# A change to a kernel

A Trainium2 kernel in raw Bass. Each change is traced through the code before it is run; then its result is given, and at the end why.

## The inputs

From the reference program:

~~~python
D_MODEL = 1024
BATCH = 1
SEQ = 256
DEPTH = 2
GRID_W = 64
CTX_LEN = 256
HEAD_DIM = 64
Q_BLOCK = 128
ROPE_THETA = 10000.0
EPS = 1e-6
M_INIT = -1e30
M_HEADS = 4
M_HEAD_DIM = 128
M_WIDTH = M_HEADS * M_HEAD_DIM
M_CHUNK = 128
CONV_K = 3
G_HEADS = 8
G_KV_HEADS = 2
W_HEADS = 8
W_KV_HEADS = 2
WINDOW = 128
N_HEADS = 8
NB_ROWS = 8
NB_COLS = 16
N_BRANCH = 4
BRANCH_WIDTH = 512
N_EXPERTS = 32
N_GROUPS = 4
EXPERTS_PER_GROUP = N_EXPERTS // N_GROUPS
TOP_K = 2
D_EXPERT = 512
MOE_BLOCK = 128
PROJ_WIDTHS = (M_WIDTH, M_WIDTH, M_WIDTH, M_WIDTH, 4 * M_HEADS,
               G_HEADS * HEAD_DIM, G_KV_HEADS * HEAD_DIM, G_KV_HEADS * HEAD_DIM,
               W_HEADS * HEAD_DIM, W_KV_HEADS * HEAD_DIM, W_KV_HEADS * HEAD_DIM,
               N_HEADS * HEAD_DIM, N_HEADS * HEAD_DIM, N_HEADS * HEAD_DIM,
               N_BRANCH * D_MODEL)
N_PROJ = sum(PROJ_WIDTHS)
kernel_name = 'hybrid_mlstm_gqa_swa_natten_moe_dit_block'
_drawn_inputs = setup_inputs
def setup_inputs(seed: int = 0) -> dict:
    key = jax.random.key(seed)
    ks = jax.random.split(key, 32)
    f32 = jnp.float32
    L, D = DEPTH, D_MODEL
    def nrm(k, shape, scale):
        return jax.random.normal(k, shape, f32) * scale
    gate_base = jnp.array([-1.0, 3.0], f32).reshape(1, 1, 2, 1)
    return {
        'x': nrm(ks[0], (BATCH, SEQ, D), 1.0),
        'c': nrm(ks[1], (BATCH, D), 1.0),
        'ctx': nrm(ks[2], (BATCH, CTX_LEN, D), 1.0),
        'c_ctx': nrm(ks[3], (D,), 1.0),
        'w_mod': nrm(ks[4], (L, D, 6 * D), 0.5 * D ** -0.5),
        'b_mod': nrm(ks[5], (L, 6 * D), 0.02),
        'norm1_g': 1.0 + nrm(ks[6], (L, D), 0.05),
        'norm2_g': 1.0 + nrm(ks[7], (L, D), 0.05),
        'w_in': nrm(ks[8], (L, D, N_PROJ), D ** -0.5),
        'm_conv_w': nrm(ks[9], (L, CONV_K, 2 * M_WIDTH), CONV_K ** -0.5),
        'm_conv_b': nrm(ks[10], (L, 2 * M_WIDTH), 0.02),
        'm_gate_b': gate_base + nrm(ks[11], (L, 2, 2, M_HEADS), 0.2),
        'm_norm_g': 1.0 + nrm(ks[12], (L, M_WIDTH), 0.05),
        'g_qnorm': 1.0 + nrm(ks[13], (L, HEAD_DIM), 0.05),
        'g_knorm': 1.0 + nrm(ks[14], (L, HEAD_DIM), 0.05),
        'w_sink': nrm(ks[15], (L, W_HEADS), 0.5),
        'n_rel_bias': nrm(ks[16], (L, N_HEADS, 2 * NB_ROWS - 1, 2 * NB_COLS - 1), 0.5),
        'w_branch': nrm(ks[17], (L, N_BRANCH, BRANCH_WIDTH, D), BRANCH_WIDTH ** -0.5),
        'w_out': nrm(ks[18], (L, D, D), D ** -0.5),
        'w_router': nrm(ks[19], (D, N_EXPERTS), D ** -0.5),
        'router_bias': nrm(ks[20], (N_EXPERTS,), 0.01),
        'e_gate': nrm(ks[21], (L, N_EXPERTS, D, D_EXPERT), D ** -0.5),
        'e_up': nrm(ks[22], (L, N_EXPERTS, D, D_EXPERT), D ** -0.5),
        'e_down': nrm(ks[23], (L, N_EXPERTS, D_EXPERT, D), D_EXPERT ** -0.5),
        'final_g': 1.0 + nrm(ks[24], (D,), 0.05),
    }
def setup_inputs(seed=0):
    import zlib
    import numpy as np
    out = dict(_drawn_inputs(seed))
    spreads = {}
    factors = {'m_conv_b': 12.215,
     'g_qnorm': 3.029,
     'g_knorm': 2.696,
     'w_sink': 30.399,
     'n_rel_bias': 3.141}
    for name, (base, spread) in spreads.items():
        noise = np.random.default_rng([zlib.crc32(name.encode()), seed]).standard_normal(out[name].shape)
        drawn = base * np.exp(spread * noise) if base else spread * noise
        out[name] = __import__('jax').numpy.asarray(drawn.astype(out[name].dtype))
    for name, factor in factors.items():
        out[name] = (out[name] * factor).astype(out[name].dtype)
    return out
~~~

## The kernel

This version passes the check below. Parts that the changes do not touch are left out, as marked.

~~~python
from contextlib import ExitStack
import numpy as np
import concourse.bass as bass
from concourse import mybir
F32 = mybir.dt.float32
I32 = mybir.dt.int32
U32 = mybir.dt.uint32
ALU = mybir.AluOpType
ACT = mybir.ActivationFunctionType
AX = mybir.AxisListType
P = 128
D = 1024
SEQ = 256
CTX = 256
TOK = SEQ + CTX
L = 2
GRID_W = 64
HD = 64
MD = 128
MH = 4
KT_D = D // P
EXPERTS = 32
GROUPS = 4
PER_GROUP = EXPERTS // GROUPS
DE = 512
EPS = 1e-6
NEG = -1e30
RING = 6
N_SLOT = 3
SLOT = 4096
N_DENSE = 3
HALF = 64
NB_ROWS, NB_COLS = 8, 16
REL_W = 2 * NB_COLS - 1
REL_H = 2 * NB_ROWS - 1
WIDTHS = (("mq", 512), ("mk", 512), ("mv", 512), ("mo", 512), ("mif", 16), ("gq", 512), ("gk", 128), ("gv", 128),
          ("wq", 512), ("wk", 128), ("wv", 128), ("nq", 512), ("nk", 512), ("nv", 512), ("gate", 4096))
COL = {}
_at = 0
for _n, _w in WIDTHS:
# ... lines 41 to 47 stand in the diff
N_TOK = (TOK, SEQ)
N_BLK = tuple(-(-N_TOK[l] // CAP[l]) for l in range(L))
CONST_COLS = {}
_at = 0
for _n, _w in (("ident", P), ("from_here", P), ("up_to_here", P), ("before", P), ("ones", P), ("fwd", 3 * P),
               ("bwd", 3 * P), ("colmask", GRID_W), ("cos", 64), ("sin", 64), ("expert", EXPERTS),
               ("falling", EXPERTS), ("gfalling", GROUPS)):
    CONST_COLS[_n] = (_at, _at + _w)
    _at += _w
N_CONST = _at
def shape_constants():
    c = np.zeros((P, N_CONST), np.float32)
    def put(name, value):
        a, b = CONST_COLS[name]
        c[:, a:b] = value
    p = np.arange(P)[:, None]
    f = np.arange(P)[None, :]
    put("ident", p == f)
    put("from_here", f >= p)
    put("up_to_here", f <= p)
    put("before", p < f)
    put("ones", 1.0)
    zero, full = np.zeros((P, P)), np.full((P, P), NEG)
    put("fwd", np.concatenate([zero, np.where(f <= p, 0.0, NEG), full], 1))
    put("bwd", np.concatenate([full, np.where(f >= p, 0.0, NEG), zero], 1))
    col = np.arange(P) % GRID_W
    start = np.clip(col - NB_COLS // 2, 0, GRID_W - NB_COLS)[:, None]
    k = np.arange(GRID_W)[None, :]
    put("colmask", np.where((k >= start) & (k < start + NB_COLS), 0.0, NEG)[:, ::-1])
    t = np.arange(SEQ)
    n_freq = HD // 4
    inv = np.float32(10000.0) ** (-np.arange(n_freq, dtype=np.float32) / np.float32(n_freq))
    ang = np.concatenate([(t // GRID_W).astype(np.float32)[:, None] * inv,
                          (t % GRID_W).astype(np.float32)[:, None] * inv], 1).astype(np.float32)
    put("cos", np.cos(ang).reshape(2, P, 32).transpose(1, 0, 2).reshape(P, 64))
    put("sin", np.sin(ang).reshape(2, P, 32).transpose(1, 0, 2).reshape(P, 64))
    put("expert", np.arange(EXPERTS))
    put("falling", EXPERTS - np.arange(EXPERTS))
    put("gfalling", GROUPS - np.arange(GROUPS))
    tok = np.stack([np.arange(4)[None, :] * rows(l) + np.arange(P)[:, None] for l in range(L)], 1).astype(np.int32)
    slot = (np.arange(P)[:, None] * EXPERTS + np.arange(EXPERTS)[None, :]).astype(np.int32)
    late = np.concatenate([np.broadcast_to(np.arange(CAP[0], dtype=np.float32), (P, CAP[0])),
                           tok.reshape(P, L * 4).astype(np.float32) + 1.0], 1)
    return np.concatenate([c, late], 1), np.concatenate([tok.reshape(P, L * 4), slot], 1)
BRANCHES = "ABCD"
STAGES = "ADBC"
HOLD = {"A": 2}
TURN_A = 1
MOD_ORDER = (2, 3, 0, 1)
PAIRS = 4
def q_tiles(l):
    return 4 if l < L - 1 else 2
def rows(l):
    return P if l < L - 1 else HALF
def sum_blocks(l, b):
    if b not in "BC":
        return []
    todo = [(l, n) for n in range(4, 12)]
    half = len(todo) // 2
    return todo[:half] if b == "B" else todo[half:]
def sum_index(l, b, j):
    return sum(len(sum_blocks(m, c)) for m in range(l + 1) for c in STAGES
               if m < l or STAGES.index(c) < STAGES.index(b)) + j
def sum_span(l, b, j):
    steps, n = stage_steps(l, b) - 1, len(sum_blocks(l, b))
    return j * steps // n, (j + 1) * steps // n
def sum_list(l, b, j):
    m, n = sum_blocks(l, b)[j]
    return [(k, part) for k in range(KT_D if m < L - 1 else KT_D // 2) for part in range(2)]
def ops_before(l, b, j):
    return sum(len(sum_list(*key)) for key in sum_order()[:sum_index(l, b, j)])
def sum_order():
    return [(l, b, j) for l in range(L) for b in "BC" for j in range(len(sum_blocks(l, b)))]
def prev_sum(at):
    l, b, j = sum_order()[at - 1]
    return l, "sum" + b, j
def sums_at(l, b, i):
    return [j for j in range(len(sum_blocks(l, b))) if sum_span(l, b, j)[1] == i]
def fill_groups(l, b):
    qt = q_tiles(l)
# ... lines 128 to 190 left out
def hybrid_moe_kernel(nc, ins, out):
# ... lines 192 to 194 left out
    with ctx:
# ... lines 196 to 200 left out
        X = sb("X", [P, 4, D])
# ... lines 202 to 224 left out
        HTOK = scr[:, 0:4096].rearrange("p (t n) -> p t n", t=4)
# ... lines 226 to 252 left out
        PB = br(WK, 1024).rearrange("p (b n) -> p b n", b=2)
        PTP = br(WK + 1024, 1024).rearrange("p (b n) -> p b n", b=2)
        EB = br(WK + 2048, 1536).rearrange("p (h n) -> p h n", h=4)
        TMP = br(6144, 512)
# ... lines 257 to 265 left out
        HID = br(3328, 768).rearrange("p (b n) -> p b n", b=2)
        XE = br(6144, 2048).rearrange("p (b n) -> p b n", b=2)
        YS = br(8192, 2048).rearrange("p (b n) -> p b n", b=2)
        XT = br(10240, 768)
        HT2 = br(11008, 256).rearrange("p (c n) -> p c n", c=2)
        SE = br(11264, 384)
        N_LATE = CAP[0] + L * 4
        LATE_C = scr[:, 0:N_LATE]
        HITS = scr[:, N_LATE:N_LATE + 8 * CAP[0]].rearrange("p (k t r) -> p k t r", k=2, t=4)
# ... lines 275 to 310 left out
        low = [ctx.enter_context(nc.psum_tensor(f"bank{i}", [P, 512], F32)) for i in range(4)]
        SP_ = ctx.enter_context(nc.psum_tensor("score_banks", [P, 2, 512], F32))
        PT_ = ctx.enter_context(nc.psum_tensor("turned_banks", [P, 2, 512], F32))
        ps = low + [SP_[:, i, :] for i in range(2)] + [PT_[:, i, :] for i in range(2)]
        h2_dram = [nc.dram_tensor(f"h2_{l}", [4 * rows(l), D], F32, kind="Internal").ap() for l in range(L)]
        mod_dram = [nc.dram_tensor(f"mod_{l}", [2, 6 * D], F32, kind="Internal").ap() for l in range(L)]
        slot_dram = [nc.dram_tensor(f"slot_{l}", [N_BLK[l] * CAP[l] * EXPERTS, 1], I32, kind="Internal").ap()
                     for l in range(L)]
        ys_dram = [nc.dram_tensor(f"ys_{l}", [N_BLK[l] * CAP[l] * EXPERTS, D], F32, kind="Internal").ap()
# ... lines 320 to 447 left out
        for l in range(L):
# ... lines 449 to 475 left out
            def add_value(b):
# ... lines 477 to 479 left out
                else:
                    src = [(slice(s_ * HALF, s_ * HALF + HALF), wb[s_ * 256:s_ * 256 + 256, :].rearrange("(j c) n -> c j n", j=4))
# ... lines 482 to 494 left out
            for b in "BC":
                for j in range(len(sum_blocks(l, b))):
                    m, n = sum_blocks(l, b)[j]
                    first, last = sum_span(l, b, j)
                    for hf in range(2):
# ... lines 500 to 504 left out
                        half_user[hf] = (100 * STAGES.index(b) + first + (last - first) * (hf + 1) / 2,
# ... lines 506 to 544 left out
        def dense_wait(eng, g):
            eng.wait_ge(dense_full, g + 1)
            return ps[g % N_DENSE]
        block = ctx.enter_context(nc.Block())
        @block.sync
        def _(sp):
            sp.dma_start(craw[:, 0, :], ins["c"]).then_inc(c_loaded, 16)
            sp.dma_start(craw[:, 1, :], ins["c_ctx"]).then_inc(c_loaded, 16)
            for l in range(L):
                for at, (dst, src, wait, arrived) in enumerate(blocks[l]):
# ... lines 555 to 557 left out
                    if (l, at) == (0, 2):
                        sp.dma_start(X[0:HALF, :, :], ins["x"][0].rearrange("(t p) d -> p t d", p=HALF)).then_inc(x_loaded, 16)
                        sp.dma_start(X[HALF:P, :, :], ins["ctx"][0].rearrange("(t p) d -> p t d", p=HALF)).then_inc(x_loaded, 16)
# ... lines 561 to 608 left out
            rows_out = out[0].rearrange("(t p) d -> p t d", p=HALF)
            for u in range(2):
                sp.wait_ge(fin_ready, u + 1)
                for h in range(2):
                    t = 2 * h + u
                    sp.dma_start(rows_out[:, t:t + 1, :], HTOK[h * HALF:h * HALF + HALF, u:u + 1, :]).then_inc(out_stored, 16)
            sp.wait_ge(out_stored, 64)
        @block.gpsimd
        def _(pool):
# ... lines 618 to 645 left out
            for l in range(L):
                table = slot_dram[l].rearrange("(b r e) o -> r b (e o)", r=CAP[l], e=EXPERTS)
                for b in range(N_BLK[l]):
                    pool.dma_start(table[:, b, :], empty_i[0:CAP[l], :]).then_inc(slots_cleared, 16)
            for l in range(L):
                PN = rows(l)
# ... lines 652 to 654 left out
                for hh in range(2):
                    if hh:
                        pool.wait_ge(bias_used, l + 1)
                    for half in range(2):
                        for h in range(4):
                            off = ((l * 8 + hh * 4 + h) * REL_H + (4 + 1 - half)) * REL_W + NB_COLS - GRID_W
                            src = bass.AP(rel.tensor, rel.offset + off, [[1, GRID_W], [REL_W, 6], [1, GRID_W]])
                            dst = EB[half * HALF:half * HALF + HALF, h, :].rearrange("p (r c) -> p r c", r=6)
# ... lines 663 to 666 left out
                def store_row(b, j):
# ... lines 668 to 670 left out
                    for s_ in range(2):
                        pool.dma_start(mod_dram[m][s_:s_ + 1, n * 512:n * 512 + 512],
                                       ROW[s_ * HALF:s_ * HALF + 1, :]).then_inc(row_stored, 16)
                    pool.wait_ge(row_stored, 32 * (at + 1))
                if l == 0:
                    pool.wait_ge(consts_loaded, 16)
                    for m in range(L):
                        first = ys_dram[m][0:CAP[m] * EXPERTS, :].rearrange("(a p) d -> p a d", p=P)
                        pool.dma_start(first, consts[:, 0:D].unsqueeze(1).to_broadcast([P, CAP[m] * EXPERTS // P, D])
# ... lines 680 to 685 left out
                for s_ in range(2 if l < L - 1 else 1):
                    rows_ = slice(s_ * HALF, s_ * HALF + HALF)
                    pool.dma_start(MODB[rows_, :], mod_dram[l][s_, 2 * D:5 * D].partition_broadcast(HALF)).then_inc(mod_loaded, 16)
                    if l < L - 1:
                        pool.dma_start(GA2[rows_, :], mod_dram[l][s_, 5 * D:6 * D].partition_broadcast(HALF)).then_inc(mod_loaded, 16)
# ... lines 691 to 701 left out
                cap = CAP[l]
# ... lines 703 to 707 left out
                def scatter(at, j):
                    pool.indirect_dma_start(ys_dram[l], bass.IndirectOffsetOnAxis(at.bitcast(U32), 0), YS[0:cap, j, :], None,
# ... lines 710 to 742 left out
                def fetch_outputs(rows_):
                    if l < L - 1:
                        for t in range(4):
                            for k in range(2):
                                at = dest_i[:, l, 4 * k + t:4 * k + t + 1].bitcast(U32)
                                dst = (XE, YS)[k][:, t, :] if t < 2 else YG[:, 2 * (t - 2) + k, :]
# ... lines 749 to 751 left out
                    for u in range(2):
                        for k in range(2):
                            at = dest2[:, 2 * k + u:2 * k + u + 1].bitcast(U32)
                            pool.indirect_dma_start((XE, YS)[k][:, u, :], None, rows_,
                                                    bass.IndirectOffsetOnAxis(at, 0)).then_inc(yg_full[u], 16)
                pool.wait_ge(dest_ready, l + 1)
                with pool.If(most > cap):
# ... lines 759 to 771 left out
                    with pool.Fori(1, N_BLK[l]) as b:
                        with pool.Fori(0, EXPERTS) as e:
                            have = pool.value_load(cnt_i[0:1, l, bass.ds(e, 1)], min_val=0, max_val=TOK)
                            with pool.If(have > b * cap):
# ... lines 776 to 793 left out
                                for hf in range(2):
                                    part = YS[0:cap, 0:1, hf * 512:hf * 512 + 512]
# ... lines 796 to 803 left out
        def _(act):
# ... lines 805 to 812 left out
            for l in range(L):
                PN = rows(l)
# ... lines 815 to 855 left out
                def pt_evac(a, w):
# ... lines 857 to 860 left out
                    act.activation(dst[:, 0:w], ps[6 + a % 2][:, 0:w], ACT.Copy).then_inc(pt_ready[a % 2], 1)
# ... lines 862 to 901 left out
                for i in range(stage_steps(l, "A")):
                    if i < len(todo):
# ... lines 904 to 907 left out
                        for d in range(2):
# ... lines 909 to 913 left out
                            last = act.activation(guard[:, i % 2, d:d + 1], bb[:, q, 4 * d + h:4 * d + h + 1], ACT.Exp,
                                                  bias=mx[:, i % 2, d, 3:4], scale=-1.0)
                        last.then_inc(w_ready, 1)
# ... lines 917 to 924 left out
                def attention(b, sqrt_at=None):
# ... lines 926 to 934 left out
                    def exponentials(i):
# ... lines 936 to 941 left out
                        for hf in range(2):
                            last = act.activation(PB[:, hf, 0:512 - lo], SP_[:, hf, lo:512], ACT.Exp, bias=nms[:, at + hf:at + hf + 1],
                                                  scale=0.125, accum_out=rsum[:, at + hf:at + hf + 1])
                        last.then_inc(pair_exp, 1)
# ... lines 946 to 990 left out
                cap = CAP[l]
# ... lines 992 to 995 left out
                def gated(n):
                    act.wait_ge(g_full, n)
                    act.wait_ge(hid_ready, n)
                    act.activation(SE[:, 0:hw], ps[2][:, 0:hw], ACT.Silu).then_inc(sg_ready, 1)
# ... lines 1000 to 1003 left out
                with act.If(most > cap):
                    with act.Fori(1, N_BLK[l]) as b:
                        with act.Fori(0, EXPERTS) as e:
                            have = act.value_load(cnt_i[0:1, l, bass.ds(e, 1)], min_val=0, max_val=TOK)
                            with act.If(have > b * cap):
                                n = act.snap(n_ov, min_val=0, max_val=4096)
                                act.wait_ge(ov_g, n + 1)
                                act.activation(SE[:, 0:hw], ps[2][:, 0:hw], ACT.Silu).then_inc(ov_sg, 1)
# ... lines 1012 to 1018 left out
        def _(pe):
            emitted = [0]
            def dense(g, mms):
# ... lines 1022 to 1025 left out
                bank = ps[g % N_DENSE]
# ... lines 1027 to 1046 left out
            for l in range(L):
                PN = rows(l)
                qt = q_tiles(l)
                NQ = qt * P
                def modulation_sum(b, j):
                    pe.wait_ge(acc_ready, sum_index(l, b, j) + 1)
                    both = l < L - 1
                    def mms(bank):
                        for s in range(2):
                            at = s * HALF if both else 0
                            m = pe.matmul(bank[at:at + HALF, :], ones[:, 0:HALF], ACC[:, s, :],
# ... lines 1058 to 1088 left out
                def evacuated(last):
                    for g in range(last - N_DENSE + 1, last + 1):
# ... lines 1091 to 1163 left out
                def pairs(b):
# ... lines 1165 to 1187 left out
                    def values(i):
# ... lines 1189 to 1194 left out
                        for n_, s in enumerate(tiles):
                            for hf in range(2):
                                at = j * P + hf * HD if b == "D" else P + hf * HD
                                v = (V_ if b == "D" else KV)[:, s, at:at + HD]
                                m = pe.matmul(ps[3][hf * HALF:hf * HALF + HALF, 0:P], v, PTP[:, hf, n_ * P:n_ * P + P],
# ... lines 1200 to 1218 left out
                def attention():
# ... lines 1220 to 1222 left out
                    def scores(i):
# ... lines 1224 to 1228 left out
                        bank = ps[4 + a % 2]
                        cols = slice(q * P, q * P + P)
                        pe.matmul(bank[:, lo:512], QT_[:, h, cols], KT_[:, h, lo:512], start=True, stop=True).then_inc(s_full, 1)
                    def turn(i):
# ... lines 1233 to 1239 left out
                        for k in range(nk):
                            m = pe.transpose(ps[6 + a % 2][:, k * P:k * P + P], src[:, k * P:k * P + P], ident)
                        m.then_inc(pt_full, 1)
                    def values(i):
# ... lines 1244 to 1250 left out
                        for n_, s in enumerate(tiles):
                            m = pe.matmul(ps[3][:, 0:MD], src[:, n_ * P:n_ * P + P], V_[:, s, h * MD:(h + 1) * MD],
# ... lines 1253 to 1279 left out
                def out_tile(t):
# ... lines 1281 to 1287 left out
                    else:
                        def mms(bank):
                            for k in range(KT_D):
                                for n in range(2):
                                    m = pe.matmul(bank[n * HALF:n * HALF + HALF, :], MG[:, k, t * HALF:t * HALF + HALF], wo[n][:, k, :],
# ... lines 1293 to 1300 left out
                def score_tile(t):
                    evacuated(G[l, "h2t", 2 * t + 1])
                    def mms(bank):
                        for k in range(KT_D):
                            for h in range(PN // HALF):
                                at = t * PN + h * HALF
                                m = pe.matmul(bank[h * HALF:h * HALF + HALF, 0:EXPERTS], HT[:, k, at:at + HALF], w_router[:, k, :],
                                              start=k == 0, stop=k == KT_D - 1)
                        return m
                    dense(G[l, "router", t], mms)
                out_tile(0)
                out_tile(1)
                out_tile(2)
                turn_tile(0)
                out_tile(3)
                turn_tile(1)
                turn_tile(2)
                score_tile(0)
                turn_tile(3)
                for t in range(1, 4):
                    score_tile(t)
                pe.wait_ge(oh_ready, l + 1)
                M = RTR[0:PN, 640:768].rearrange("p (t e) -> p t e", t=4)
                def ranks(bank):
                    rows_ = bank[0:PN, 0:128].rearrange("p (t e) -> p t e", t=4)
                    pe.matmul(rows_, const("before")[0:PN, 0:PN], M, start=True, stop=False)
                    for s in range(3):
                        m = pe.matmul(rows_[:, s + 1:4, :], ones[0:PN, 0:PN], M[:, s:s + 1, :].to_broadcast([PN, 3 - s, EXPERTS]),
                                      start=False, stop=s == 2)
                    return m
                dense(G[l, "rank", 0], ranks)
                def total(bank):
                    for s in range(4):
                        m = pe.matmul(bank[0:PN, 0:EXPERTS], ones[0:PN, 0:PN], M[:, s, :], start=s == 0, stop=s == 3)
                    return m
                dense(G[l, "rank", 1], total)
                def tokens_of_slots(bank):
                    for k in range(2):
                        pe.wait_ge(hits_ready, 2 * l + k + 1)
                        for t in range(4):
                            m = pe.matmul(bank[0:CAP[l], 0:EXPERTS], HITS[0:PN, k, t, 0:CAP[l]], WHO[0:PN, k, t, :],
                                          start=k == 0 and t == 0, stop=k == 1 and t == 3)
                    return m
                dense(G[l, "rank", 2], tokens_of_slots)
                evacuated(G[l, "rank", 2])
                cap = CAP[l]
                eb = EXPERTS * l
                def turn_tokens(par, pn):
                    xe = XE[0:cap, par, :].rearrange("c (p k) -> c k p", k=KT_D)
                    for k in range(KT_D):
                        m = pe.transpose(ps[k // 4][:, (k % 4) * cap:(k % 4) * cap + cap], xe[:, k, :], ident[0:cap, 0:cap])
                    return m
                XTv = XT[:, 0:8 * cap].rearrange("p (k c) -> p k c", k=8)
                def hidden(bank, w):
                    if TILED[l]:
                        for k in range(KT_D):
                            for hf in range(2):
                                m = pe.matmul(ps[bank][hf * HALF:hf * HALF + cap, 0:256], XTv[:, k, :],
                                              w[:, k, hf * 256:hf * 256 + 256], start=k == 0, stop=k == KT_D - 1)
                        return m
                    for f in range(4):
                        for k in range(KT_D):
                            for hf in range(2):
                                rows_ = slice(hf * HALF, hf * HALF + HALF)
                                m = pe.matmul(ps[bank][rows_, f * cap:f * cap + cap],
                                              w[:, k, f * P + hf * HALF:f * P + hf * HALF + HALF], XTv[:, k, :],
                                              start=k == 0, stop=k == KT_D - 1)
                    return m
                def down(n, w, par):
                    hv = HID[:, par, 0:4 * cap].rearrange("p (f c) -> p f c", f=4)
                    for f in range(4):
                        m = pe.matmul(ps[4 + n][0:cap, :], hv[:, f, :], w[:, f, n * 512:n * 512 + 512],
                                      start=f == 0, stop=f == 3)
                    return m
                def down_held(w, par):
                    hv = HID[:, par, 0:4 * cap].rearrange("p (f c) -> p f c", f=4)
                    for f in range(4):
                        for hf in range(2):
                            m = pe.matmul(ps[4][hf * HALF:hf * HALF + HALF, :], hv[:, f, 0:HALF], w[:, f, hf * 512:hf * 512 + 512],
                                          start=f == 0, stop=f == 3)
# ... lines 1381 to 1387 stand in the diff
                    for c in range(2):
                        m = pe.transpose(ps[6][:, c * P:c * P + P], HID[:, par, c * P:c * P + P], ident)
                    return m
                def down_tiled(w):
                    for f in range(4):
                        lhs = HT2[:, f % 2, (f // 2) * HALF:(f // 2) * HALF + HALF]
                        for hf in range(2):
                            m = pe.matmul(ps[4][hf * HALF:hf * HALF + HALF, :], lhs, w[:, f, hf * 512:hf * 512 + 512],
                                          start=f == 0, stop=f == 3)
                    return m
                def gathered_turn(j, arrived_, n):
                    wait_alone(pe, (xe_full[j], arrived_), (xt_ready, n))
                    turn_tokens(j, cap).then_inc(xt_full, 1)
                def expert(i, j, next_too):
                    n = eb + 2 * i + j + 1
                    pe.wait_ge(xt_full, n)
                    pe.sem_inc(xe_used, 1)
                    pe.wait_ge(xt_ready, n + 1)
                    hidden(2, expert_weights(pe, l, 3 * j, i, 512)).then_inc(g_full, 1)
                    hidden(3, expert_weights(pe, l, 3 * j + 1, i, 512)).then_inc(u_full, 1)
                    if next_too:
                        gathered_turn(1 - j, 8 * eb + 16 * (i + j) + 16, n + 1)
                    w = expert_weights(pe, l, 3 * j + 2, i, D)
                    pe.wait_ge(hid_ready, n + 1)
                    pe.wait_ge(y_done, n)
                    down_held(w, j)
                def tiled(i, j, before, after):
                    n = eb + 2 * i + j + 1
                    pe.wait_ge(xt_full, n)
                    pe.sem_inc(xe_used, 1)
                    pe.wait_ge(xt_ready, n + 1)
                    pe.wait_ge(sg_ready, n - 1)
                    hidden(2, expert_weights(pe, l, 3 * j, i, 512)).then_inc(g_full, 1)
                    pe.wait_ge(hid_ready, n)
                    if before:
                        turn_hidden(1 - j).then_inc(ht_full, 1)
                    hidden(3, expert_weights(pe, l, 3 * j + 1, i, 512)).then_inc(u_full, 1)
                    if after:
                        gathered_turn(1 - j, 8 * eb + 16 * (i + j) + 16, n + 1)
                    if before:
                        tiled_down(i - 1 + j, 1 - j, n - 1)
                def tiled_down(i, j, n):
                    w = expert_weights(pe, l, 3 * j + 2, i, D)
                    pe.wait_ge(ht_ready, n - eb)
                    pe.wait_ge(y_done, n)
                    down_tiled(w).then_inc(y_full, 2)
                gathered_turn(0, 8 * eb + 16, eb + 1)
                if TILED[l]:
                    tiled(0, 0, False, True)
                    with pe.Fori(0, EXPERTS // 2 - 1) as i:
                        tiled(i, 1, True, True)
                        tiled(i + 1, 0, True, True)
                    tiled(EXPERTS // 2 - 1, 1, True, False)
                    pe.wait_ge(hid_ready, eb + EXPERTS + 1)
                    turn_hidden(1).then_inc(ht_full, 1)
                    tiled_down(EXPERTS // 2 - 1, 1, eb + EXPERTS)
                else:
                    with pe.Fori(0, EXPERTS // 2 - 1) as i:
                        for j in range(2):
                            expert(i, j, True)
                    for j in range(2):
                        expert(EXPERTS // 2 - 1, j, j == 0)
                pe.wait_ge(cnt_ready, l + 1)
                most = pe.value_load(cnt_i[0:1, l, EXPERTS:EXPERTS + 1], min_val=0, max_val=TOK)
                with pe.If(most > cap):
                    pe.wait_ge(y_done, eb + EXPERTS + 1)
                    with pe.Fori(1, N_BLK[l]) as b:
                        with pe.Fori(0, EXPERTS) as e:
                            have = pe.value_load(cnt_i[0:1, l, bass.ds(e, 1)], min_val=0, max_val=TOK)
                            with pe.If(have > b * cap):
                                n = pe.snap(n_ov, min_val=0, max_val=4096)
                                wait_alone(pe, (ovx, 16 * n + 16))
                                turn_tokens(0, cap).then_inc(ov_xt, 1)
                                pe.wait_ge(ov_xtr, n + 1)
                                pe.wait_ge(ov_w[0], 16 * n + 16)
                                hidden(2, OVA.rearrange("p (k n) -> p k n", k=8)).then_inc(ov_g, 1)
                                pe.wait_ge(ov_w[1], 16 * n + 16)
                                hidden(3, OVB.rearrange("p (k n) -> p k n", k=8)).then_inc(ov_u, 1)
                                pe.wait_ge(ov_w[2], 16 * n + 16)
                                pe.wait_ge(ov_hid, n + 1)
# ... lines 1468 to 1479 left out
        def _(dve):
# ... lines 1481 to 1490 left out
            def spread_c(stage):
                for s in range(2):
                    dst = CS[stage][:, :, s * HALF:s * HALF + HALF]
                    last = dve.tensor_copy(dst, csil[:, s, :].unsqueeze(2).to_broadcast([P, KT_D, HALF]))
                step(last)
                dve.memset(one_row[:, :], 1.0).then_inc(cs_ready, 1)
            def add_output(l, t):
                if l < L - 1:
                    y0, y1 = (XE[:, t, :], YS[:, t, :]) if t < 2 else (YG[:, 2 * t - 4, :], YG[:, 2 * t - 3, :])
                    w = [wn[:, l, k, t:t + 1] for k in range(2)]
                else:
                    y0, y1 = XE[:, t, :], YS[:, t, :]
# ... lines 1503 to 1510 left out
            for l in range(L):
                PN = rows(l)
# ... lines 1513 to 1536 left out
                for t in range(4):
                    last = dve.scalar_tensor_tensor(out=HTOK[:, t, :], in0=X[:, t, :], scalar=rstd[:, t:t + 1],
                                                    in1=MODA[:, D:2 * D], op0=ALU.mult, op1=ALU.mult)
                step(last)
# ... lines 1541 to 1582 left out
                def o_evac(a, dst):
                    dve.wait_ge(o_full, a + 1)
                    dve.tensor_copy(dst, ps[3][:, 0:MD]).then_inc(o_done, 1)
# ... lines 1586 to 1605 left out
                def weigh(i):
# ... lines 1607 to 1612 left out
                    for d in range(2):
                        step(dve.scalar_tensor_tensor(out=w_[:, d, lo:512], in0=ps[4 + a % 2][:, lo:512], scalar=MD ** -0.5,
# ... lines 1615 to 1645 left out
                for t in range(qt):
                    for h in range(MH):
                        o_ = O[:, t, h * MD:(h + 1) * MD]
                        last = dve.scalar_tensor_tensor(out=o_, in0=o_, scalar=hrs[:, 4 * t + h:4 * t + h + 1],
                                                        in1=m_norm[:, l, h * MD:(h + 1) * MD], op0=ALU.mult, op1=ALU.mult)
                        step(last)
# ... lines 1652 to 1699 left out
                def sum_rows(b, i):
                    for j in sums_at(l, b, i):
                        at = sum_index(l, b, j)
                        both = l < L - 1
                        pn = P if both else HALF
# ... lines 1705 to 1779 left out
                def attention(b):
                    c0, todo = ITEMS[l, b]
                    n = len(todo)
                    def peaks(i):
# ... lines 1784 to 1808 left out
                        if b == "C":
                            step(dve.scalar_tensor_tensor(out=nms[:, cols], in0=nm[:, cols], scalar=0.125,
                                                          in1=nsink[:, l, j:j + 5:4], op0=ALU.mult, op1=ALU.min))
                            last = dve.tensor_tensor(esink[:, cols], nms[:, cols], sink[:, l, j:j + 5:4], ALU.add)
                        else:
                            last = dve.tensor_scalar(nms[:, cols], nm[:, cols], 0.125, None, ALU.mult)
                        last.then_inc(pair_peak, 1)
                    def normalise(i):
# ... lines 1817 to 1824 left out
                        for hf in range(2):
                            last = dve.tensor_scalar(PB[:, hf, 0:w], PB[:, hf, 0:w], rden[:, hf:hf + 1], None, ALU.mult)
                        last.then_inc(pair_p, 1)
                    def outputs(i):
# ... lines 1829 to 1831 left out
                        dve.tensor_copy(OT[b][:, j, q * P:q * P + P], ps[3][:, 0:P]).then_inc(pair_done, 1)
                    for i in range(n + 1):
# ... lines 1834 to 1850 left out
                        for j in range(len(sum_blocks(l, b))):
                            first, last = sum_span(l, b, j)
                            ops, width = sum_list(l, b, j), last - first
                            part = ops[len(ops) * (i - first) // width:len(ops) * (i - first + 1) // width] if first <= i < last else []
# ... lines 1855 to 1865 left out
                def residual(t):
                    for n in range(2):
# ... lines 1868 to 1870 left out
                        src = bank[0:PN, :] if l < L - 1 else bank[n * HALF:n * HALF + HALF, :]
                        last = dve.scalar_tensor_tensor(out=TMP[0:PN, :], in0=src, scalar=0.5,
                                                        in1=GA1[0:PN, cols], op0=ALU.mult, op1=ALU.mult)
                        if l < L - 1 or n:
                            free_step(g, last)
                        else:
                            step(last)
# ... lines 1878 to 1896 left out
                SCO, SEL, SELM, OH = r4(0, 32), r4(128, 32), r4(256, 32), (r4(384, 32), r4(512, 32))
# ... lines 1898 to 1917 left out
                for t in range(4):
                    for g_ in range(GROUPS):
                        last = dve.max(T8[:, t, g_, :], SEL[:, t, g_ * 8:g_ * 8 + 8])
                step(last)
# ... lines 1922 to 1928 left out
                for k in range(2):
                    first_max(OH[k], SELM, EQ, const("falling"), 32)
                    step(dve.tensor_tensor(EQ, SCO, OH[k], ALU.mult))
                    step(dve.tensor_reduce(W[k], EQ, AX.X, ALU.add))
                    if k == 0:
                        step(dve.scalar_tensor_tensor(out=SELM, in0=OH[0], scalar=2 * NEG, in1=SELM, op0=ALU.mult, op1=ALU.add))
                dve.tensor_tensor(M, OH[0], OH[1], ALU.add).then_inc(oh_ready, 1)
                step(dve.tensor_tensor(WS, W[0], W[1], ALU.add))
                step(dve.reciprocal(WS, WS))
                for k in range(2):
                    step(dve.tensor_tensor(wn[0:PN, l, k, :], W[k], WS, ALU.mult))
                dve.wait_ge(late_loaded, 16 * (l + 1))
                for k in range(2):
                    step(dve.tensor_tensor(WHO[0:PN, k], OH[k], wide(LATE_C[0:PN, CAP[0] + 4 * l:CAP[0] + 4 * l + 4], 32), ALU.mult))
                g = G[l, "rank", 0]
                bank = dense_wait(dve, g)
                rank = bank[0:PN, 0:128].rearrange("p (t e) -> p t e", t=4)
                for k in range(2):
                    step(dve.tensor_tensor(EQ, rank, OH[k], ALU.mult))
                    step(dve.tensor_reduce(m1, EQ, AX.X, ALU.add))
                    dve.tensor_tensor(HITS[0:PN, k, :, 0:CAP[l]], LATE_C[0:PN, 0:CAP[l]].unsqueeze(1).to_broadcast([PN, 4, CAP[l]]),
                                      wide(m1, CAP[l]), ALU.is_equal).then_inc(hits_ready, 1)
                    dve.wait_ge(hits_ready, 2 * l + k + 1)
                free_step(g, dve.scalar_tensor_tensor(out=RK, in0=rank, scalar=float(EXPERTS), in1=over(const("expert"), 32),
                                                      op0=ALU.mult, op1=ALU.add))
                for k in range(2):
                    step(dve.tensor_tensor(EQ, RK, OH[k], ALU.mult))
                    step(dve.tensor_reduce(DF[:, 4 * k:4 * k + 4], EQ, AX.X, ALU.add))
                g = G[l, "rank", 2]
                bank = dense_wait(dve, g)
                none = RTR[0:CAP[l], 1340:1372]
                step(dve.tensor_scalar(none, bank[0:CAP[l], 0:32], 0.0, float(EMPTY), ALU.is_equal, ALU.mult))
                free_step(g, dve.scalar_tensor_tensor(out=idx_all[0:CAP[l], l, :], in0=bank[0:CAP[l], 0:32], scalar=-1.0, in1=none,
                                                      op0=ALU.add, op1=ALU.add))
                dve.sem_inc(idx_ready, 1)
                g = G[l, "rank", 1]
                bank = dense_wait(dve, g)
                free_step(g, dve.tensor_copy(CF[:, 0:32], bank[0:PN, 0:32]))
                step(dve.tensor_reduce(CF[:, 32:33], CF[:, 0:32], AX.X, ALU.max))
                dve.tensor_copy(cnt_i[0:1, l, :], CF[0:1, :]).then_inc(cnt_ready, 1)
                dve.tensor_copy(dest_i[0:PN, l, :], DF).then_inc(dest_ready, 1)
                dve.wait_ge(dest_ready, l + 1)
                if l + 1 < L:
                    spread_c("mod_a")
                else:
                    for h in range(2):
                        part = slice(h * HALF, h * HALF + HALF)
                        for k in range(2):
                            at = 4 * k + 2 * h
                            dve.tensor_copy(dest2[part, 2 * k:2 * k + 2], dest_i[0:HALF, l, at:at + 2])
                            last = dve.tensor_copy(wn2[part, k, :], wn[0:HALF, l, k, 2 * h:2 * h + 2])
                    step(last)
                    step(dve.tensor_copy(X[HALF:P, 0:2, :], X[0:HALF, 2:4, :]))
                    dve.sem_inc(both_halves, 1)
                cap = CAP[l]
                eb = EXPERTS * l
                hw = 4 * cap
                def take_tokens(xt_done):
                    for hf in range(2):
                        last = dve.tensor_copy(XT[:, hf * hw:hf * hw + hw], ps[hf][:, 0:hw])
                    last.then_inc(xt_done, 1)
                def take_outputs(par, done):
                    for hf in range(2):
                        src = ps[4][hf * HALF:hf * HALF + HALF, :] if TILED[l] else ps[4 + hf][0:cap, :]
                        last = dve.tensor_copy(YS[0:cap, par, hf * 512:hf * 512 + 512], src)
                    last.then_inc(done, 1)
                if l == 0:
                    for s_ in (xt_ready, hid_ready, y_done):
                        dve.sem_inc(s_, 1)
                def expert(i, j, next_too):
                    n = eb + 2 * i + j + 1
                    dve.wait_ge(sg_ready, n)
                    dve.wait_ge(u_full, n)
                    dve.tensor_tensor(HID[:, j, 0:hw], SE[:, 0:hw], ps[3][:, 0:hw], ALU.mult).then_inc(hid_ready, 1)
                    if next_too:
                        dve.wait_ge(xt_full, n + 1)
                        take_tokens(xt_ready)
                    dve.wait_ge(y_full, 2 * n - 1)
                    dve.wait_ge(ys_stored[j], stored_before(l) + 16 * i)
                    for hf in range(2):
# ... lines 2009 to 2015 stand in the diff
                def multiply(n, j):
                    dve.wait_ge(sg_ready, n)
                    dve.wait_ge(u_full, n)
                    dve.tensor_tensor(HID[:, j, 0:256], SE[:, 0:256], ps[3][:, 0:256], ALU.mult).then_inc(hid_ready, 1)
                def finish(i, j, n):
                    dve.wait_ge(y_full, 2 * n)
                    dve.wait_ge(ys_stored[j], stored_before(l) + 16 * i)
                    take_outputs(j, y_done)
                def tiled(i, j, before, after):
                    n = eb + 2 * i + j + 1
                    multiply(n, j)
                    if after:
                        dve.wait_ge(xt_full, n + 1)
                        take_tokens(xt_ready)
                    if before:
                        finish(i - 1 + j, 1 - j, n - 1)
                    dve.wait_ge(ht_full, n - eb)
                    take_hidden(ht_ready)
                dve.wait_ge(ys_stored[1], 16)
                step(dve.tensor_scalar(row_all[0:cap, l, :], idx_all[0:cap, l, :], EMPTY // 2, EMPTY, ALU.is_ge, ALU.mult))
                dve.tensor_tensor(row_all[0:cap, l, :], row_all[0:cap, l, :], slotid[0:cap, :], ALU.add).then_inc(rows_ready, 1)
                dve.wait_ge(xt_full, eb + 1)
                take_tokens(xt_ready)
                if TILED[l]:
                    tiled(0, 0, False, True)
                    with dve.Fori(0, EXPERTS // 2 - 1) as i:
                        tiled(i, 1, True, True)
                        tiled(i + 1, 0, True, True)
                    tiled(EXPERTS // 2 - 1, 1, True, False)
                    finish(EXPERTS // 2 - 1, 1, eb + EXPERTS)
                else:
                    with dve.Fori(0, EXPERTS // 2 - 1) as i:
                        for j in range(2):
                            expert(i, j, True)
                    for j in range(2):
                        expert(EXPERTS // 2 - 1, j, j == 0)
                dve.wait_ge(cnt_ready, l + 1)
                most = dve.value_load(cnt_i[0:1, l, EXPERTS:EXPERTS + 1], min_val=0, max_val=TOK)
                with dve.If(most > cap):
                    with dve.Fori(1, N_BLK[l]) as b:
                        with dve.Fori(0, EXPERTS) as e:
                            have = dve.value_load(cnt_i[0:1, l, bass.ds(e, 1)], min_val=0, max_val=TOK)
                            with dve.If(have > b * cap):
                                n = dve.snap(n_ov, min_val=0, max_val=4096)
                                dve.wait_ge(ov_xt, n + 1)
                                take_tokens(ov_xtr)
                                dve.wait_ge(ov_sg, n + 1)
                                dve.wait_ge(ov_u, n + 1)
                                dve.tensor_tensor(HID[:, 0, 0:hw], SE[:, 0:hw], ps[3][:, 0:hw], ALU.mult).then_inc(ov_hid, 1)
                                if TILED[l]:
                                    dve.wait_ge(ov_ht, n + 1)
                                    take_hidden(ov_htr)
                                else:
                                    dve.sem_inc(ov_htr, 1)
                                dve.wait_ge(ov_y, 2 * n + 2)
                                take_outputs(0, ov_yd)
                                dve.reg_add(n_ov, n_ov, 1)
            def final(u):
                dve.wait_ge(ss_ready, 4 * L + u + 1)
                dve.tensor_scalar(ss[:, u:u + 1], ss[:, u:u + 1], 1.0 / D, EPS, ALU.mult, ALU.add).then_inc(var_ready, 1)
                dve.wait_ge(std_ready, L + u + 1)
                step(dve.reciprocal(rstd[:, u:u + 1], ss[:, u:u + 1]))
                dve.scalar_tensor_tensor(out=HTOK[:, u, :], in0=X[:, u, :], scalar=rstd[:, u:u + 1], in1=G1[:, :],
                                         op0=ALU.mult, op1=ALU.mult).then_inc(fin_ready, 1)
            add_output(L - 1, 0)
            add_output(L - 1, 1)
            dve.wait_ge(next_loaded, 32 * (L - 1) + 16)
            final(0)
            final(1)
def columns(v):
    v = np.asarray(v)
    return np.ascontiguousarray(np.moveaxis(v.reshape(v.shape[:-1] + (v.shape[-1] // P, P)), -1, 0))
def row_tiles(w):
    w = np.asarray(w)
    return np.ascontiguousarray(np.swapaxes(w.reshape(w.shape[:-2] + (w.shape[-2] // P, P, w.shape[-1])), -3, -2))
_INS = ['x', 'c', 'ctx', 'c_ctx', 'w_mod', 'b_mod', 'norm1_g', 'norm2_g', 'w_in', 'm_conv_w', 'm_conv_b', 'm_gate_b',
        'm_norm_g', 'g_qnorm', 'g_knorm', 'w_sink', 'n_rel_bias', 'w_branch', 'w_out', 'w_router', 'router_bias',
        'e_gate', 'e_up', 'e_down', 'final_g', 'w_if']
def kernel(**inputs):
    import concourse.bacc as _bacc
# ... lines 2096 to 2112 left out
~~~

## The check

Each version is built for the chip and then run in the instruction-level simulator with its race detector on. The run must end, and the outputs must be finite and agree with the reference within bounds. A version can fail by a data race, a semaphore race, a deadlock, NaN or inf, wrong values, a read of memory that it has not written, or a refusal by the build. The simulator fills memory that was never written with NaN and refuses most reads of bytes that still belong to an earlier tile.

## Change 1, to the kernel above

~~~diff
--- before.py
+++ after.py
@@ -41,7 +41,7 @@
     COL[_n] = _at
     _at += _w
 N_PROJ = _at
-CAP = (96, 64)
+CAP = (80, 64)
 TILED = (False, True)
 N_PAR = 16 * (2 + L * 8)
 EMPTY = 1 << 20
@@ -1381,7 +1381,7 @@
                     m.then_inc(y_full, 1)
                     for f in range(4):
                         for t in range(4):
-                            m = pe.matmul(ps[5][t * 32:t * 32 + 32, 0:256], hv[:, f, HALF:cap], w[:, f, t * 256:t * 256 + 256],
+                            m = pe.matmul(ps[5][t * 32:t * 32 + cap - HALF, 0:256], hv[:, f, HALF:cap], w[:, f, t * 256:t * 256 + 256],
                                           start=f == 0, stop=f == 3)
                     m.then_inc(y_full, 1)
                 def turn_hidden(par):
@@ -2009,7 +2009,7 @@
                         dve.tensor_copy(YS[0:HALF, j, hf * 512:hf * 512 + 512], ps[4][hf * HALF:hf * HALF + HALF, :])
                     dve.wait_ge(y_full, 2 * n)
                     for t in range(4):
-                        last = dve.tensor_copy(YS[HALF:cap, j, t * 256:t * 256 + 256], ps[5][t * 32:t * 32 + 32, 0:256])
+                        last = dve.tensor_copy(YS[HALF:cap, j, t * 256:t * 256 + 256], ps[5][t * 32:t * 32 + cap - HALF, 0:256])
                     last.then_inc(y_done, 1)
                 def take_hidden(done):
                     dve.tensor_copy(HT2[:, :, :], ps[6][:, 0:2 * P].rearrange("p (c n) -> p c n", c=2)).then_inc(done, 1)
~~~

### Trace

1. The hunks.
- Hunk 1: `CAP` goes from (96, 64) to (80, 64). It touches `N_BLK[0]`, `late`, `N_LATE`, `HITS`, `WHO` offsets into `LATE_C`, `slot_dram`, `ys_dram`, and layer 0's `cap` and `hw` in `XT`, `HID`, `SE`, `YS`, `ps[0..5]`.
- Hunk 2: in `down_held`, the output in `ps[5]` spans `cap - HALF` partitions from `t * 32` instead of 32.
- Hunk 3: the DVE `expert` copy out of `ps[5]` reads the same narrowed range.

2. Derived sizes. `N_BLK[0] = ceil(512/80) = 7`, before 6. `N_LATE = 80 + 8 = 88`, before 104; `late` has `CAP[0] + L * 4` columns, also 88. `HITS` spans `scr[:, 88:728]`, 640 columns = 2 x 4 x 80. Layer 1 uses `HITS[..., 0:64]` and `LATE_C[0:PN, 0:64]`, inside 80. `WHO` reads `LATE_C[..., 80 + 4l : 84 + 4l]`, the place where `late` puts `tok + 1`. Writer and reader move together.

3. DRAM tables. `slot_dram[0]` and `ys_dram[0]` have 7 x 80 x 32 = 17920 rows. The destination index is `rank * 32 + expert`, at most 511 x 32 + 31 = 16383, in bounds. The prefill `first` covers 2560 rows = 20 x 128, so `(a p)` divides.

4. Does the extra clearing DMA break a wait? `pool.dma_start(table[:, b, :], empty_i[0:CAP[l], :]).then_inc(slots_cleared, 16)` runs `N_BLK[l]` times: 7 + 4 = 11 DMAs, total 176, before 160. A wait on a literal 160 would be met by different increments. The wait on `slots_cleared` is in lines left out, so the printed lines do not decide it; every printed use takes the count from `N_BLK`.

5. Hunk 2 by hand, `cap = 80`, `hw = 320`. `hv[:, f, HALF:cap]` is [128, 16], so the output has 16 partitions: t=0 0:16, t=1 32:48, t=2 64:80, t=3 96:112. The Trainium skill's "TensorE: Matmul & The Clock Gate" says the output's start partition sets the column tile and must be 0, 32, 64 or 96; all four starts qualify. Four groups are open in one bank, each with `start=f == 0`. Does one clear another? The Trainium skill's "PSUM — Partial Sum Buffer" says a first matmul clears the bank only over the quadrants it writes, rounded up to 32 partitions, and groups in different quadrants are independent. Each t keeps its own quadrant. The page warns that the inactive partitions (16:32 and so on) get their bit set with old data, which harms a later matmul lacking the first flag. The printed writers of `ps[5]` are `down` (`start=f == 0` on `[0:cap]`), `scores` (`start=True`) and `down_held` itself, so each clears first. All these matmuls use K=128, one row tile.

6. Hunk 3. `YS[64:80, j, t*256:...]` takes 16 partitions from `ps[5][t*32:t*32+16]`, exactly the rows written in step 5; shapes agree at [16, 256]. The read follows `dve.wait_ge(y_full, 2 * n)`, and the second `m.then_inc(y_full, 1)` sits on the last matmul; the TensorE page states matmuls complete in program order. For n=1 the wait is 2, n=16 32, n=32 64, unchanged. The next overwrite waits on `pe.wait_ge(y_done, n)`. `scatter` reads `YS[0:cap, j, :]`: rows 0:64 from `ps[4]`, rows 64:80 from `ps[5]`, none unwritten.

7. Other layer 0 shapes. `turn_tokens` writes `ps[k // 4][:, (k % 4)*80 : +80]`, columns 0:320; `take_tokens` reads `0:hw` = 0:320 into `XT[:, 0:640]`, within 768. `hidden` writes `f*80:f*80+80` for f=0..3 on both halves; each `f` group finishes before the next clears bits, and only bits are cleared. `SE[:, 0:320]` and `HID[:, j, 0:320]` fit 384. `tokens_of_slots` writes `bank[0:80, 0:32]` and DVE reads `bank[0:80, 0:32]`. Every read equals its write.

8. Overflow path. Layer 0 routes 1024 assignments over 32 experts, mean 32. With `most > 80` the path runs where before it needed 96. Ranks of 80 and above match no `LATE_C` column, so they leave block 0. The loops use `Fori(1, N_BLK[l])` and `have > b * cap`: b=1 80, b=3 240, b=6 480, covering 560 >= 512. `take_outputs` reads `ps[4 + hf][0:cap]`, written by `down`. Counters `ov_*` follow `n_ov`, independent of `cap`. Much of the pool side is in lines left out.

9. Weighing. No printed line gives a certain fault. The riskiest new access is the narrowed read of `ps[5]`, closed by `dve.wait_ge(y_full, 2 * n)` and by matching slices in hunks 2 and 3. The remaining risks, both possible only, are the unseen wait on `slots_cleared` and the overflow path if an expert exceeds 80 tokens. The forecast is a pass.

Verdict before the run: it passes the check (chance of passing: 82 in 100).

### Result

The version passed the check. It also gave the right result on a Trainium2 chip.

## Why change 1 passed

A near version was refused by the build:

~~~text
AssertionError: matmul output partition dimension mismatch: expected 16 (lhsT free dimension), but got 32
  line 1018, in hybrid_moe_kernel: @block.tensor
  line 1447, in _: expert(i, j, True)
  line 1413, in expert: down_held(w, j)
  line 1384, in down_held: m = pe.matmul(ps[5][t * 32:t * 32 + 32, 0:256], hv[:, f, HALF:cap], w[:, f, t * 256:t * 256 + 256],
~~~

From that version to this one:

~~~diff
--- before.py
+++ after.py
@@ -1382,5 +1382,5 @@
                     for f in range(4):
                         for t in range(4):
-                            m = pe.matmul(ps[5][t * 32:t * 32 + 32, 0:256], hv[:, f, HALF:cap], w[:, f, t * 256:t * 256 + 256],
+                            m = pe.matmul(ps[5][t * 32:t * 32 + cap - HALF, 0:256], hv[:, f, HALF:cap], w[:, f, t * 256:t * 256 + 256],
                                           start=f == 0, stop=f == 3)
                     m.then_inc(y_full, 1)
@@ -2010,5 +2010,5 @@
                     dve.wait_ge(y_full, 2 * n)
                     for t in range(4):
-                        last = dve.tensor_copy(YS[HALF:cap, j, t * 256:t * 256 + 256], ps[5][t * 32:t * 32 + 32, 0:256])
+                        last = dve.tensor_copy(YS[HALF:cap, j, t * 256:t * 256 + 256], ps[5][t * 32:t * 32 + cap - HALF, 0:256])
                     last.then_inc(y_done, 1)
                 def take_hidden(done):
~~~

The weakest place was the second half of `down_held`. The stationary operand `hv[:, f, HALF:cap]` has `cap - HALF` columns: 32 at `cap = 96`, 16 at `cap = 80`. The rule comes from the message: a matmul's output partition count must equal the free dimension of `lhsT`. The near version kept `ps[5][t * 32:t * 32 + 32, 0:256]` and was refused with "expected 16 (lhsT free dimension), but got 32". In the original kernel that line was protected by 96 - 64 = 32. The slice `t * 32:t * 32 + cap - HALF` gives 0:16, 32:48, 64:80 and 96:112.

The DVE copy takes the same slice, so its source matches the 16 rows of `YS[HALF:cap, ...]` and holds only rows the matmuls wrote; no run of a version with that copy alone unchanged is shown. The starts stay 32 apart, so each of the four open groups owns a quadrant, and the Trainium skill's "PSUM — Partial Sum Buffer" states that groups in different quadrants of one bank are independent. The read stays behind `dve.wait_ge(y_full, 2 * n)`. These printed sizes follow `CAP`: `N_BLK[0]` = 7, `N_LATE` = 88, `hw` = 320. The chip result comes from its own run.

The trace in hindsight. Step 5 decided it: `hv[:, f, HALF:cap]` is [128, 16], so the output needs 16 partitions, the count the near version's message demands; step 6 matched the copy to it. Step 4 rested on left-out lines; the pass with the race detector on settles that the 11 clearing DMAs (176) break no wait in this run. Step 8 rested on left-out pool lines and on the call of `down`, which is not printed; step 5's list of `ps[5]` writers covers printed lines only. No run shows whether any expert exceeded 80 tokens, so the overflow doubt stays open.

To carry over. When a capacity constant shrinks, look for literals that equalled an expression of it (here 32 for `cap - HALF`), and check that each matmul's output partition count equals the `lhsT` free size and that the copy out of PSUM reads the same rows.
